# A change to a kernel

A Trainium2 kernel in raw Bass. Each change is traced through the code before it is run; then its result is given, and at the end why.

## The inputs

From the reference program:

~~~python
D_MODEL = 2048
BATCH = 1
SEQ = 256
DEPTH = 1
CTX_LEN = 256
GRID_W = 64
A_HEADS = 8
A_DK = 128
A_DV = 128
A_WIDTH = A_HEADS * A_DK
B_WIDTH = 1024
CONV_W = 3
D_FF = 5632
CHUNK = 64
EPS = 1e-6
REC_COLS = 4 * A_WIDTH
IN_COLS = REC_COLS + A_WIDTH + 3 * B_WIDTH + 2 * D_MODEL
N_META = 16
BLOCK_Q = 128
SB_HEADS = 8
SB_HEAD_DIM = 128
SB_WIDTH = SB_HEADS * SB_HEAD_DIM
DIFF_HEADS = 8
DIFF_QK_DIM = 64
DIFF_V_DIM = 2 * DIFF_QK_DIM
DIFF_QK_WIDTH = DIFF_HEADS * 2 * DIFF_QK_DIM
DIFF_WIDTH = DIFF_HEADS * DIFF_V_DIM
MIX_WIDTH = SB_WIDTH + DIFF_WIDTH
IN_SIZES = (SB_WIDTH, SB_WIDTH, SB_WIDTH, SB_WIDTH,
            DIFF_QK_WIDTH, DIFF_QK_WIDTH, DIFF_WIDTH, DIFF_WIDTH)
IN_WIDTH = 4 * SB_WIDTH + 2 * DIFF_QK_WIDTH + 2 * DIFF_WIDTH
ROPE_THETA = 500000.0
ROT_DIM = DIFF_QK_DIM // 4
RMS_EPS = 1e-6
SUBLN_EPS = 1e-5
_drawn_inputs = setup_inputs
def setup_inputs(seed=0):
    out = dict(first_inputs(seed))
    for name, value in second_inputs(seed + 1).items():
        if name != "x":
            out[name + "_2"] = value
    return out
def setup_inputs(seed=0):
    import zlib
    import numpy as np
    out = dict(_drawn_inputs(seed))
    spreads = {}
    factors = {'ctx': 8.0,
     'c_ctx': 8.0,
     'norm1_g': 6.082,
     'lb_raw': 8.0,
     'a_norm_g': 8.0,
     'norm2_g': 8.0,
     'ffn_db': 8.0,
     'norm_w_2': 3.953,
     'q_norm_w_2': 8.0,
     'k_norm_w_2': 7.693,
     'lambda_q1_2': 4.045,
     'lambda_k1_2': 2.941,
     'subln_w_2': 8.0}
    for name, (base, spread) in spreads.items():
        noise = np.random.default_rng([zlib.crc32(name.encode()), seed]).standard_normal(out[name].shape)
        drawn = base * np.exp(spread * noise) if base else spread * noise
        out[name] = __import__('jax').numpy.asarray(drawn.astype(out[name].dtype))
    for name, factor in factors.items():
        out[name] = (out[name] * factor).astype(out[name].dtype)
    return out
~~~

## The kernel

This version passes the check below. Parts that the changes do not touch are left out, as marked.

~~~python
from contextlib import ExitStack
import numpy as np
import concourse.bass as bass
from concourse import mybir
F32 = mybir.dt.float32
F32R = mybir.dt.float32r
U32 = mybir.dt.uint32
ACT = mybir.ActivationFunctionType
ALU = mybir.AluOpType
AX = mybir.AxisListType
P = 128
D = 2048
KD = D // P
T = 256
HEADS = 8
FF = 5632 // P
NMETA = 16
TA = T + NMETA
GRID = 64
EPS = 1e-6
SUBLN_EPS = 1e-5
LAM_INIT = 0.8 - 0.6
LEVELS = 8
NEG = -1e30
DT = 11
DH = 6
PHASES = [
# ... lines 28 to 37 left out
UNIT0, PROD0 = {}, {}
_u = _s = 0
for _n, _it, _k in PHASES:
    UNIT0[_n], PROD0[_n] = _u, _s
# ... lines 42 to 44 left out
ITERS = {n: it for n, it, _ in PHASES}
KINDS = {n: k for n, _, k in PHASES}
VCOLS = {}
# ... lines 48 to 53 left out
NVEC = _o
CCOLS = {}
# ... lines 56 to 60 left out
SBQ = ((0, 0, T), (T, T - P - NMETA, P + NMETA), (2 * T - P + NMETA, T - NMETA, NMETA))
SBW = sum(w for _, _, w in SBQ)
# ... lines 63 to 69 left out
CHAIN = {"v_rec": 7, "v_mix": 22, "v_merge": 4, "v_up": 16, "v_attn": 22, "a_mix": 3, "a_attn": 4}
class Chain:
    def __init__(self, eng, sem):
        self.eng, self.sem, self.base, self.n, self.start = eng, sem, 0, 0, 0
    def enter(self, i, per):
        self.per, self.n, self.start = per, 0, self.base + i * per
    def leave(self, iters, name):
        assert self.n == self.per, f"CHAIN {name} {self.n}"
        self.base += iters * self.per
        self.n, self.start = 0, self.base
    def link(self, ins):
        self.n += 1
        ins.then_inc(self.sem, 1)
        self.eng.wait_ge(self.sem, self.start + self.n)
    def mark(self, ins):
        self.n += 1
        ins.then_inc(self.sem, 1)
    def wait(self):
        self.eng.wait_ge(self.sem, self.start + self.n)
    def wait_but_last(self):
        self.eng.wait_ge(self.sem, self.start + self.n - 1)
    def straight(self):
        self.base = self.base + self.n
        self.n, self.start = 0, self.base
def build(nc, xct, metat, crow, vec, con1, con2, wts, wdown, park, outt):
    ctx = ExitStack()
    with ctx:
        base = 16512
        def at(name, kb, shape, dt=F32):
            return nc.alloc_sbuf_tensor_at(name, shape, dt, offset=base + int(kb * 1024))
        def sem(name):
            return ctx.enter_context(nc.semaphore(name))
        RAW = at("raw", 0, [P, 4, 16, P])
        HI = at("hi", 32, [P, 2, 16, P], F32R)
        LO = at("lo", 48, [P, 2, 16, P], F32R)
        HX = at("hx", 64, [P, 4, KD, T], F32R)
        YAB = at("yab", 96, [P, 4, HEADS, T], F32R)
        XC = at("xc", 128, [P, 2, KD, T])
        SQ1 = at("sq1", 160, [P, 2, 4, 2, T])
        SS1 = at("ss1", 194, [P, 2, T])
        CS32 = at("cs32", 56, [P, KD, 32])
        ROW = at("row", 58, [P, 2, 4 * P])
        RS1 = at("rs1", 176, [P, 2, T])
        N1 = at("n1", 178, [P, 2, 2, T])
        FG = at("fg", 144, [P, 2, HEADS, T])
        VT = at("vt", 160, [P, 2, HEADS * P])
        ST = at("st", 168, [P, 2, HEADS, P])
        QF = at("qf", 176, [P, HEADS, T])
        MRG = at("mrg", 144, [P, 2, KD, T], F32R)
        X1 = at("x1", 128, [P, KD, T])
        SH = at("sh", 96, [P, FF, T], F32R)
        SL = at("sl", 140, [P, FF, T], F32R)
        XF = at("xf", 64, [P, KD, T])
        U2 = at("u2", 96, [P, 2, KD, TA], F32R)
        MIX = at("mix", 130, [P, 2, 2 * HEADS, T], F32R)
# ... lines 125 to 127 left out
        VEC = at("vec", cbase, [P, NVEC])
        MODV = at("modv", cbase + 2.75, [P, 6 * KD, 2])
        AM1 = at("am1", cbase + 3.5, [P, KD, 2])
        AM2 = at("am2", cbase + 3.625, [P, KD])
        LBV = at("lbv", cbase + 3.6875, [P, 3, 16])
        CS = at("cs", cbase + 3.875, [P, KD, 2])
        ONESR = at("onesr", cbase + 4.0, [P, P])
        SMALL = at("small", cbase + 4.5, [P, 32])
        SG = at("sg", 128, [P, 2, 2, T])
        FC = at("fc", 132, [P, 2, T])
        EXC = at("exc", 136, [P, 2, T])
        KDT = at("kdt", 138, [P, 4, P])
        VS = at("vs", 140, [P, 2, T])
        VCT = at("vct", 142, [P, 2, P])
        SGQ = at("sgq", 143, [P, T])
        ONE = at("one", 184, [P, T])
        CROW = at("crow_all", 185, [P, D])
        CROWB = at("crow_b", 176, [P, D])
        CGATE = at("cgate", 160, [P, D])
        AR = at("ar", 128, [P, 4, T])
        TT0 = at("tt0", 132, [P, 3, T])
        QK = at("qk", 135, [P, 4, T])
        QLA = at("qla", 139, [P, 2, 2, T])
        KS = at("ks", 143, [P, T])
        TT1 = at("tt1", 184, [P, 3, P])
        QLB = at("qlb", 185.5, [P, 1, 2, T])
        ON = at("on", 187.5, [P, 2, P])
        YT = at("yt", 188.5, [P, T])
        SC = at("sc", 189.5, [P, 2, T])
        QS = at("qs", 191.5, [P, 2, T])
        GS = at("gs", 193.5, [P, T])
        SGG = at("sgg", 194.5, [P, T])
        UP = at("up", 195.5, [P, T + 8])
        SCB = at("scb", cbase + 4.625, [P, T])
        GA = at("ga", 184, [P, T])
        GB = at("gb", 185, [P, T])
# ... lines 164 to 166 left out
        ZERO = at("zero", 196.25, [P, T])
        RS2 = at("rs2", 187, [P, T])
        N2 = at("n2", 188, [P, 8, T])
        AT = at("at", 184, [P, 6, GRID + 2])
        CV = at("cv", 185.75, [P, T])
# ... lines 172 to 174 left out
        RSF = at("rsf", 190, [P, T])
        METT = at("mett", 80, [P, KD, NMETA])
        METB = at("metb", 81, [P, KD, NMETA])
        SQM = at("sqm", 82, [P, KD, NMETA])
        SQMS = at("sqms", 83, [P, NMETA])
        RTOK = at("rtok", 184, [P, TA])
        SGB = at("sgb", 185.25, [P, T])
        SGD = at("sgd", 186.25, [P, T])
        a0 = 80
        DQK = at("dqk", a0, [P, 2, TA])
        DN = at("dn", a0 + 2.125, [P, 2, TA])
        DR = at("dr", a0 + 4.25, [P, 2, TA])
        DV = at("dv", a0 + 6.375, [P, TA])
        DVT = at("dvt", a0 + 7.4375, [P, 3, P])
        SV = at("sv", a0 + 8.9375, [P, TA])
        SVT = at("svt", a0 + 10, [P, 3, P])
        SQF = at("sqf", a0 + 11.5, [P, T])
        GSB = at("gsb", a0 + 13.5625, [P, T])
        GDF = at("gdf", a0 + 14.5625, [P, T])
        b0 = 162 + NC2 / 256
        SS = at("ss", b0, [P, 2, P + NMETA + TA])
        WTS = at("wts", b0 + 3.25, [P, SBW])
        ZS = at("zs", b0 + 4.875, [P, SBW])
        LZ = at("lz", b0 + 6.5, [P, SBW])
        AZ = at("az", b0 + 8.125, [P, SBW])
        SKF = at("skf", b0 + 9.75, [P, 3 * P])
        MT = at("mt", b0 + 11.25, [P, T])
        OD = at("od", b0 + 12.25, [P, T])
        RSD = at("rsd", b0 + 13.25, [P, T])
        ONEP = at("onep", b0 + 14.25, [P, P])
        ON128 = at("on128", b0 + 14.75, [P, P])
        ATS = at("ats", b0 + 15.25, [P, 24])
        OUTS = at("outs", 80, [P, KD, T])
        ACC = ctx.enter_context(nc.psum_tensor("acc", [P, 4, 512], F32))
        AUX = ctx.enter_context(nc.psum_tensor("aux", [P, 4, 512], F32))
        raw_full = [sem(f"raw_full{i}") for i in range(4)]
        hi_half, lo_half = sem("hi_half"), sem("lo_half")
        mm_half = sem("mm_half")
        bank_free = sem("bank_free")
        v_chain, a_chain = sem("v_chain"), sem("a_chain")
# ... lines 215 to 221 left out
        n1_ready, h1_aff, hx_ready = sem("n1_ready"), sem("h1_aff"), sem("hx_ready")
# ... lines 223 to 249 left out
        def vc(name, j=0, n=1):
            o = VCOLS[name][0] + j
            return VEC[:, o:o + n]
        def vcd(name, j):
            return VEC[:, bass.ds(VCOLS[name][0] + j, 1)]
        def c1(name):
            o, w = CCOLS[name]
            return CON1[:, o:o + w]
        def c2(name):
            o, w = C2COLS[name]
            return CON2[:, o:o + w]
        def unit(ph, i, p):
            L = len(KINDS[ph])
            return UNIT0[ph] + i * L + p, UNIT0[ph] // 4 + i * (L // 4) + p // 4
        def prod_index(ph, i, p):
            k = KINDS[ph]
            n = p - k[:p].count("m")
            return PROD0[ph] + i * (len(k) - k.count("m")) + n
        def used(ph, i, p):
            return 2 * (unit(ph, i, p)[0] - UNIT0["rec"])
        def halves(ph):
            return ((0, DH), (DH, DT)) if ph == "down" else ((0, 8), (8, 16))
        block = ctx.enter_context(nc.Block())
        @block.sync
        def _(sp):
            def load(ph, i, p, first=False):
                u, u4 = unit(ph, i, p)
                if ph == "mod1" or first:
                    if not (ph == "mod1" and first):
                        sp.wait_ge(mm_half, 2 * (u - 3))
                else:
                    sp.wait_ge(lo_half, used(ph, i, p) - 6)
                if ph == "down":
                    src = wdown[bass.ds(u - UNIT0[ph], 1)].rearrange("a p t n -> (a p) t n")
                    sp.dma_start(RAW[:, p % 4, 0:DT, :], src).then_inc(raw_full[p % 4], 16)
                else:
                    w = u if UNIT0[ph] < UNIT0["down"] else u - 64
                    src = wts[bass.ds(w, 1)].rearrange("a p t n -> (a p) t n")
                    sp.dma_start(RAW[:, p % 4, :, :], src).then_inc(raw_full[p % 4], 16)
            sp.dma_start(VEC[:], vec).then_inc(in_vec, 16)
            sp.dma_start(XC[:], xct).then_inc(in_x, 16)
            for p in range(4):
                load("mod1", 0, p, True)
            sp.dma_start(CROW[:], crow.broadcast_to([P, D])).then_inc(in_crow, 16)
            sp.dma_start(CON1[:], con1).then_inc(in_con, 16)
            with sp.Fori(1, ITERS["mod1"]) as i:
                for p in range(4):
                    load("mod1", i, p)
            for p in range(len(KINDS["rec"])):
                load("rec", 0, p, p < 4)
            with sp.Fori(1, ITERS["rec"]) as i:
                for p in range(len(KINDS["rec"])):
                    load("rec", i, p)
            for ph, iters, kinds in PHASES[2:4]:
                with sp.Fori(0, iters) as i:
                    for p in range(len(kinds)):
                        load(ph, i, p)
            sp.wait_ge(ya_ready, 1 + HEADS)
            sp.dma_start(X1[:], xct[:, 0]).then_inc(in_x1, 16)
            with sp.Fori(0, ITERS["out"]) as i:
                for p in range(8):
                    load("out", i, p)
            with sp.Fori(0, ITERS["up"]) as i:
                for p in range(4):
                    load("up", i, p)
            with sp.Fori(0, ITERS["down"]) as i:
                for p in range(8):
                    load("down", i, p)
            with sp.Fori(0, ITERS["attn"]) as i:
                for p in range(8):
                    load("attn", i, p)
            with sp.Fori(0, ITERS["proj"]) as i:
                for p in range(4):
                    load("proj", i, p)
        @block.gpsimd
        def _(pool):
            pool.wait_ge(crow_set, 1)
            pool.dma_start(park[:, 0:KD // 2, :].rearrange("p k t -> p (k t)"), CROW[:]).then_inc(crow_out, 16)
            pool.wait_ge(bank_free, PROD0["mix"])
            nc.gpsimd.memset(AR[:, 1:4:2, :], 1.0).then_inc(hd_ones, 1)
            with pool.Fori(1, ITERS["mix"]) as i:
                pool.wait_ge(bank_free, PROD0["mix"])
                pool.wait_ge(qs_ready, i)
                nc.gpsimd.memset(AR[:, 1:4:2, :], 1.0).then_inc(hd_ones, 1)
            pool.wait_ge(crow_out, 16)
            pool.wait_ge(qs_ready, HEADS)
            pool.dma_start(CROWB[:], park[:, 0:KD // 2, :].rearrange("p k t -> p (k t)")).then_inc(in_crowb, 16)
            pool.wait_ge(in_crowb, 16)
            pool.wait_ge(bank_free, PROD0["up"])
            pool.dma_start(park, X1[:]).then_inc(x1_out, 16)
            pool.wait_ge(x1_out, 16)
            pool.wait_ge(mm_half, 2 * PROD0["down"])
            pool.dma_start(XF[:], park).then_inc(in_x1b, 16)
            pool.dma_start(METT[:], metat.rearrange("(k p) t -> p k t", p=P)).then_inc(in_meta, 16)
            pool.wait_ge(mm_half, 2 * PROD0["attn"])
            pool.dma_start(CON2[:], con2).then_inc(in_con2, 16)
            with pool.Fori(0, ITERS["proj"]) as i:
                for p in range(4):
                    pool.wait_ge(bank_free, prod_index("proj", i, p) + 1)
                    dst = outt[bass.ds(4 * i + p, 1)].rearrange("a p t -> (a p) t")
                    pool.dma_start(dst, OUTS[:, bass.ds(4 * i + p, 1), :].rearrange("p a t -> p (a t)")).then_inc(out_done, 16)
            pool.wait_ge(x1_out, 16)
            pool.wait_ge(out_done, 16 * KD)
        @block.scalar
        def _(act):
            A = nc.scalar
# ... lines 356 to 358 left out
            def hi(ph, i, p):
                L = len(KINDS[ph])
                if p < L and KINDS[ph][p] == "m":
                    return
                q, slot = prod_index(ph, i, p), prod_index(ph, 0, p) % 2
                act.wait_ge(raw_full[p % 4], 16 * (unit(ph, i, p)[1] + 1))
                for h, (a, b) in enumerate(halves(ph) if p < L else ((0, 8), (8, 16))):
                    need = 2 if ph == "down" and p == L else h + 1
                    act.wait_ge(mm_half, 2 * (q - 2) + need)
                    A.activation(HI[:, slot, a:b, :], RAW[:, p % 4, a:b, :], ACT.Copy).then_inc(hi_half, 1)
            def done(ph, i, p):
                act.wait_ge(mm_half, 2 * prod_index(ph, i, p) + 2)
            def tables(name):
                A.preload_act_table_set(name)
            LOGEXP, SIGMOID, SILU = "natural_log_exp_and_others", "sigmoid_and_others", "silu_and_others"
# ... lines 374 to 385 left out
            def rows(i):
                done("mod1", i, 3)
                if i >= 2:
                    act.wait_ge(col_mm, i - 1)
                A.activation(ROW[:, i % 2, :], ACC[:, i % 4, :], ACT.Copy).then_inc(bank_free, 4)
            act.wait_ge(sq1_read, 4)
            rows(0)
            act.wait_ge(in_crow, 16)
# ... lines 394 to 400 left out
            def affine(j):
                act.wait_ge(n1_ready, j + 1)
                for s in range(2):
                    ins = A.activation(N1[:, j % 2, s, :], N1[:, j % 2, s, :], ACT.Identity,
                                       bias=MODV[:, j, s:s + 1], scale=AM1[:, j, s:s + 1])
                ins.then_inc(h1_aff, 1)
            for i in range(1, ITERS["mod1"] + 1):
                if i < ITERS["mod1"]:
                    rows(i)
                affine(2 * i - 2)
                affine(2 * i - 1)
            hi("rec", 0, 0)
            tables(SIGMOID)
            with act.Fori(0, ITERS["rec"]) as i:
                for d in (0, 1):
                    hi("rec", i, 2 * d + 2)
                    done("rec", i, 2 * d)
                    act.wait_ge(bank_free, prod_index("rec", i, 2 * d) - 3)
                    A.activation(SG[:, d].rearrange("p s t -> p (s t)"), ACC[:, d, :], ACT.Sigmoid).then_inc(gate_sig, 1)
                hi("rec", i, 6)
                act.wait_ge(kd_tr, 1 + i + 1)
                A.activation(KDT[:].rearrange("p a b -> p (a b)"), AUX[:, 0, :], ACT.Copy).then_inc(kdt_ready, 1)
                hi("rec", i, 8)
                done("rec", i, 6)
                act.wait_ge(bank_free, prod_index("rec", i, 0))
                A.activation(SGQ[:], ACC[:, 3, 0:T], ACT.Sigmoid).then_inc(gate_sig, 1)
                act.wait_ge(s_mm, 1 + i + 1)
                A.activation(ST[:, :, bass.ds(i, 1), :].rearrange("p s a d -> p s (a d)"),
                             AUX[:, 2, 0:2 * P].rearrange("p (s d) -> p s d", s=2), ACT.Copy).then_inc(s_ready, 1)
            GSIG = 3 * HEADS
            def mix_norm(i):
                act.wait_ge(o_mm, 1 + i + 1)
                for t in range(2):
                    ins = A.activation(ON[:, t, :], AUX[:, 3, t * P:(t + 1) * P], ACT.Square,
                                       accum_out=SMALL[:, 4 + t:5 + t])
                ch.link(ins)
                ch.link(A.activation(SMALL[:, 6:8], SMALL[:, 4:6], ACT.Ln, scale=1.0 / P, bias=SMALL[:, 0:1]))
                ch.link(A.activation(SMALL[:, 8:10], SMALL[:, 6:8], ACT.Exp, scale=-0.5))
                A.activation(SMALL[:, 10:12], SMALL[:, 8:10], ACT.Copy).then_inc(o_rstd, 1)
            def mix_head(i, peeled):
                f = FG[:, :, bass.ds(i, 1), :].rearrange("p d a t -> p d (a t)")
# ... lines 442 to 450 left out
                A.activation(TT0[:, 0:2, :], f, ACT.Copy)
                A.activation(TT0[:, 2, :], f[:, 0, :], ACT.Copy).then_inc(hd_init, 1)
                hi("mix", i, 2)
                if not peeled:
# ... lines 455 to 521 left out
                def high(a, b):
                    for k in range(a, b):
                        A.activation(U2[:, 0, k, NMETA:TA], XF[:, k, :], ACT.Identity, scale=AM1[:, k, 0:1]).then_inc(u2_high, 1)
# ... lines 525 to 547 left out
            def second_norm():
                act.wait_ge(ss3_mm, 1 + KD + 1)
                A.activation(RTOK[:, 0:NMETA], AUX[:, 2, 0:NMETA], ACT.Ln, bias=SMALL[:, 0:1])
                A.activation(RSF[:], AUX[:, 0, 0:T], ACT.Ln, bias=SMALL[:, 0:1])
                ch.link(A.activation(RTOK[:, NMETA:TA], AUX[:, 1, 0:T], ACT.Ln, bias=SMALL[:, 22:23]))
                A.activation(RTOK[:], RTOK[:], ACT.Exp, scale=-0.5).then_inc(rs4_done, 1)
                A.activation(RSF[:], RSF[:], ACT.Exp, scale=-0.5).then_inc(rs3_done, 1)
                ch.straight()
            GSIG = GSIG + HEADS + 2 * KD
# ... lines 557 to 609 left out
        def _(pe):
            for one in (kd_tr, v_tr, s_mm, o_mm, ss2_mm, ss3_mm, d_sc, dv_tr, d_av, b_z, bv_tr, b_av):
                pe.sem_inc(one, 1)
            def mm(*a, **k):
                return pe.matmul(*a, **k)
            def prod(ph, i, p, xh, xl, out, groups=None, bank_wait=None, between=None,
                     inputs=None, each=1, needs=None):
                q, slot = prod_index(ph, i, p), prod_index(ph, 0, p) % 2
                if bank_wait is None:
                    pe.wait_ge(bank_free, q - 3)
                elif bank_wait is not False:
                    pe.wait_ge(bank_free, bank_wait)
                n = halves(ph)[1][1]
                for h, (a, b) in enumerate(halves(ph)):
                    if h and between:
                        between()
                    pe.wait_ge(lo_half, used(ph, i, p) + h + 1)
                    for k in range(a, b):
                        if needs and k in needs:
                            pe.wait_ge(inputs, needs[k])
                        elif inputs and not needs and k % 4 == 0:
                            pe.wait_ge(inputs, each * (k // 4 + 1))
                        first, last = groups(k) if groups else (k == 0, k == n - 1)
                        o = out(k)
                        mm(o, HI[:, slot, k, :], xh(k), start=first, stop=False)
                        mm(o, HI[:, slot, k, :], xl(k), start=False, stop=False)
                        ins = mm(o, LO[:, slot, k, :], xh(k), start=False, stop=last)
                    ins.then_inc(mm_half, 1)
            def rows(i, p):
                u, u4 = unit("mod1", i, p)
                pe.wait_ge(raw_full[p], 16 * (u4 + 1))
                for k in range(KD):
                    j = 32 * (k % 4)
                    ins = mm(ACC[j:j + 32, i % 4, p * P:(p + 1) * P], CS32[:, k, :], RAW[:, p, k, :], start=k < 4,
                             stop=k >= KD - 4, tile_position=(0, j))
                ins.then_inc(mm_half, 2)
            def turns(i):
                pe.wait_ge(bank_free, 4 * i + 4)
                if i >= 2:
                    pe.wait_ge(am1_ready, i - 1)
                for p in range(4):
                    ins = mm(AUX[:, 1 + i % 2, 2 * p:2 * p + 2], ROW[:, i % 2, p * P:(p + 1) * P], vc("sel", 0, 2), start=True, stop=True)
                ins.then_inc(col_mm, 1)
            pe.wait_ge(c_silu, 1)
            for i in range(ITERS["mod1"]):
                for p in range(4):
                    if i >= 4 and p == 0:
                        pe.wait_ge(bank_free, 4 * (i - 3))
                    rows(i, p)
                    if i == 0 and p == 3:
                        pe.wait_ge(sq1_read, 4)
                        mm(AUX[:, 0, :], ONESR[:], SS1[:].rearrange("p s t -> p (s t)"), start=True, stop=True).then_inc(ss1_mm, 1)
                    if i > 0 and p == 0:
                        turns(i - 1)
            turns(ITERS["mod1"] - 1)
            with pe.Fori(0, ITERS["rec"]) as i:
                xch, xcl = (lambda k: HX[:, 0:3:2, k, :]), (lambda k: HX[:, 1:4:2, k, :])
                for p in range(3):
                    prod("rec", i, 2 * p, xch, xcl, lambda k: ACC[:, p, :].rearrange("p (s t) -> p s t", s=2),
                         inputs=hx_ready if p == 0 else None, each=4)
                def turns():
                    pe.wait_ge(kd_ready, i + 1)
                    pe.wait_ge(kdt_ready, 1 + i)
                    for d in range(2):
                        for t in range(2):
                            ins = pe.transpose(AUX[:, 0, (2 * d + t) * P:(2 * d + t + 1) * P], EXC[:, d, t * P:(t + 1) * P], c1("ident"))
                    ins.then_inc(kd_tr, 1)
                    pe.wait_ge(bank_free, prod_index("rec", i, 4) + 1)
                    pe.wait_ge(vt_ready, 1 + i)
                    for s in range(2):
                        for t in range(2):
                            ins = pe.transpose(AUX[:, 1, (2 * s + t) * P:(2 * s + t + 1) * P], VS[:, s, t * P:(t + 1) * P], c1("ident"))
                    ins.then_inc(v_tr, 1)
# ... lines 683 to 688 left out
                    for t in range(2):
                        ins = mm(AUX[:, 2, d * P:(d + 1) * P], KDT[:, 2 * d + t, :], VCT[:, t, :], start=t == 0, stop=t == 1)
                ins.then_inc(s_mm, 1)
            pe.wait_ge(s_ready, 1 + HEADS)
            def ql(l):
                return QLB[:, 0] if l % 3 == 2 else QLA[:, l % 3]
            def mix_level(i, l):
                pe.wait_ge(ql_ready, 8 * i + l + 1)
                pe.wait_ge(tile_read, 9 * i + (l if l > 1 else 0))
                q, k = ql(l)[:, 0, :], ql(l)[:, 1, :]
                for t in range(2):
                    far = t if l < LEVELS - 1 else 1 - t
                    ins = mm(AUX[:, l % 2, t * P:(t + 1) * P], k[:, t * P:(t + 1) * P], q[:, far * P:(far + 1) * P],
                             start=True, stop=True)
                ins.then_inc(tile_mm, 1)
            def mix_same(i):
                pe.wait_ge(ks_ready, i + 1)
                pe.wait_ge(ya_ready, i)
                for t in range(2):
                    ins = mm(AUX[:, 2, t * P:(t + 1) * P], KS[:, t * P:(t + 1) * P], QK[:, 0, t * P:(t + 1) * P], start=True, stop=True)
                ins.then_inc(tile_mm, 1)
            def mix_outputs(i):
                pe.wait_ge(tile_read, 9 * i + 9)
                pe.wait_ge(qs_ready, i + 1)
                pe.wait_ge(on_ready, i)
                for t in range(2):
                    o = AUX[:, 3, t * P:(t + 1) * P]
                    for s in range(2):
                        mm(o, SC[:, s, t * P:(t + 1) * P], VT[:, s, bass.ds(i * P, P)], start=s == 0, stop=False)
                    for d in range(2):
                        ins = mm(o, QS[:, d, t * P:(t + 1) * P], ST[:, d, bass.ds(i, 1), :].rearrange("p a d -> p (a d)"),
                                 start=False, stop=d == 1)
                ins.then_inc(o_mm, 1)
            def mix_turn(i, last=False):
                pe.wait_ge(on_ready, i + 1)
                if not last:
                    pe.wait_ge(tile_read, 9 * i + 10)
                for t in range(2):
                    ins = pe.transpose(AUX[:, 2, T + t * P:T + (t + 1) * P], ON[:, t, :], c1("ident"))
                ins.then_inc(on_tr, 1)
# ... lines 729 to 746 left out
            def merge_columns(i, peeled=False):
                xh, xl = (lambda k: HX[:, 0, k, :]), (lambda k: HX[:, 1, k, :])
                for jj in range(4):
# ... lines 750 to 759 left out
                    prod("merge", i, p + 2, lambda k: YAB[:, 2 - 2 * (k // 8), k % 8, :], lambda k: YAB[:, 3 - 2 * (k // 8), k % 8, :],
                         lambda k: ACC[:, (b + 2) % 4, (1 - k // 8) * T:(2 - k // 8) * T], lambda k: (k % 8 == 0, k % 8 == 7),
                         between=(lambda: pe.wait_ge(ya_ready, 1 + HEADS)) if first else None)
            merge_columns(0, True)
            pe.wait_ge(zero_set, 1)
# ... lines 765 to 768 left out
                def squares(n):
                    pe.wait_ge(sq2_done, 1 + 4 * i + n + 1)
                    mm(AUX[:, 0, 0:T], ONESR[:], SQ2[:, n % 2, :], start=False, stop=False).then_inc(ss2_mm, 1)
# ... lines 772 to 783 left out
            with pe.Fori(0, ITERS["down"]) as i:
                def squares(n):
                    pe.wait_ge(zero_set, 2)
                    pe.wait_ge(sq3_done, 1 + 2 * i + n + 1)
                    pe.wait_ge(sq3f_done, 1 + 2 * i + n + 1)
                    for m in range(2):
                        ins = mm(AUX[:, m, 0:T], ONESR[:], SQ3[:, n % 2, m, :], start=False, stop=False)
                    ins.then_inc(ss3_mm, 1)
                for jj in range(2):
                    for q in range(4):
# ... lines 794 to 797 left out
                        prod("down", i, p, lambda k: SH[:, DT * q + k, :], lambda k: SL[:, DT * q + k, :],
                             lambda k: ACC[:, jj, 0:T], lambda k: (q == 0 and k == 0, q == 3 and k == DT - 1),
                             bank_wait=u - 4 if q == 0 else False,
                             between=(lambda: squares(jj - 1)) if q == 1 else None)
            def last_squares():
                pe.wait_ge(sq3_done, 1 + KD)
                pe.wait_ge(sq3f_done, 1 + KD)
                pe.wait_ge(sqm_sum, 1)
                mm(AUX[:, 2, 0:NMETA], ONESR[:], SQMS[:], start=True, stop=True)
                for m in range(2):
                    ins = mm(AUX[:, m, 0:T], ONESR[:], SQ3[:, 1, m, :], start=False, stop=True)
                ins.then_inc(ss3_mm, 1)
            def attn_head(i, peeled):
                def proj(p, meta, between=None, inputs=None, needs=None):
                    a = 0 if meta else NMETA
                    prod("attn", i, p, lambda k: U2[:, 0, k, a:TA], lambda k: U2[:, 1, k, a:TA],
                         lambda k: ACC[:, p % 4, 0:TA - a], between=between, inputs=inputs, needs=needs)
                def tokens_major(src, bank):
                    for n, (a, w) in enumerate(((0, P), (P, P), (2 * P, NMETA))):
                        ins = pe.transpose(AUX[0:w, bank, n * P:(n + 1) * P], src[:, a:a + w], c1("ident"))
                    return ins
# ... lines 819 to 851 left out
                def turns():
                    if peeled:
                        pe.wait_ge(lam_exp, 1)
                    pe.wait_ge(d_w, i + 1)
                    q1 = P + NMETA
                    for n, a in enumerate((q1 + P, 0, q1)):
                        pe.transpose(AUX[:, 3, n * P:(n + 1) * P], SS[:, 0, a:a + P], c1("ident"))
                    for n, a in enumerate((P, q1 + 2 * P)):
                        ins = pe.transpose(AUX[0:NMETA, 0, n * P:(n + 1) * P], SS[:, 0, a:a + NMETA], c1("ident"))
                    ins.then_inc(d_wtr, 1)
# ... lines 862 to 893 left out
        def _(dve):
            V = nc.vector
# ... lines 896 to 899 left out
            def lo(ph, i, p, only=(0, 1)):
                L = len(KINDS[ph])
                if p < L and KINDS[ph][p] == "m":
                    return
                s, slot = prod_index(ph, i, p) - ROWS1, prod_index(ph, 0, p) % 2
                for h in only:
                    a, b = (halves(ph) if p < L else ((0, 8), (8, 16)))[h]
                    dve.wait_ge(hi_half, 2 * s + h + 1)
                    V.tensor_tensor(LO[:, slot, a:b, :], RAW[:, p % 4, a:b, :], HI[:, slot, a:b, :].bitcast(F32),
                                    ALU.subtract).then_inc(lo_half, 1)
            def done(ph, i, p):
                dve.wait_ge(mm_half, 2 * prod_index(ph, i, p) + 2)
            def mod_unit(ph, i, p, col, row):
                dve.wait_ge(raw_full[p % 4], 16 * (unit(ph, i, p)[1] + 1))
                w = RAW[:, p % 4].rearrange("p k n -> p (k n)")
                V.scalar_tensor_tensor(w, w, 1.0, row[:], ALU.mult, ALU.mult,
                                       accum_out=MODV[:, bass.ds(col, 1), 0:1].rearrange("p a b -> p (a b)")
                                       ).then_inc(lo_half, 2)
            def split_small(dst_hi, dst_lo, src, ready=None):
                link(V.tensor_copy(dst_hi, src))
                ins = V.tensor_tensor(dst_lo, src, dst_hi.bitcast(F32), ALU.subtract)
                return ins
# ... lines 922 to 933 left out
            V.tensor_tensor(LBV[:, 0, :], r0, LBV[:, 2, :], ALU.subtract)
            V.tensor_tensor(LBV[:, 1, :], r1, LBV[:, 2, :], ALU.subtract).then_inc(lb_max, 1)
            dve.wait_ge(c_sig, 1)
            V.tensor_tensor(CS32[:, :, 0:2], CS[:], vc("c", 0, 2 * KD).rearrange("p (k s) -> p k s", s=2), ALU.mult).then_inc(c_silu, 1)
            dve.wait_ge(lb_exp, 1)
            link(V.tensor_tensor(LBV[:, 2, :], LBV[:, 0, :], LBV[:, 1, :], ALU.add))
# ... lines 940 to 943 left out
            def columns(i):
                dve.wait_ge(col_mm, i + 1)
                at2 = lambda t: t[:, 2 * i:2 * i + 2, :]
                acc = lambda n: AUX[:, 1 + i % 2, 0:8].rearrange("p (j n s) -> p n j s", j=2, n=2)[:, n]
                per = lambda t: t.unsqueeze(2).broadcast_to([P, 2, 2])
                V.tensor_tensor(at2(MODV), acc(0), per(vc("bmod", 2 * i, 2)), ALU.add)
                link(V.tensor_tensor(at2(AM1), acc(1), per(AM2[:, 2 * i:2 * i + 2]), ALU.add))
                V.tensor_tensor(at2(AM1), at2(AM1), per(vc("norm1", 2 * i, 2)), ALU.mult).then_inc(am1_ready, 1)
            def normed(j):
                V.tensor_tensor(N1[:, j % 2], XC[:, :, j, :], RS1[:], ALU.mult).then_inc(n1_ready, 1)
            def inputs(j):
                dve.wait_ge(h1_aff, j + 1)
                hh, hl = HX[:, 0:3:2, j, :], HX[:, 1:4:2, j, :]
                link(V.tensor_copy(hh, N1[:, j % 2]))
                V.tensor_tensor(hl, N1[:, j % 2], hh.bitcast(F32), ALU.subtract).then_inc(hx_ready, 1)
                dve.wait_ge(hx_ready, j + 1)
            for g in range(4):
                dve.wait_ge(sq1_done, g + 1)
# ... lines 962 to 975 left out
            V.tensor_tensor(CROW[:], CROW[:], CGATE[:], ALU.mult).then_inc(crow_set, 1)
            dve.wait_ge(crow_set, 1)
            for i in range(1, ITERS["mod1"]):
                columns(i)
                normed(2 * i)
                inputs(2 * i - 1)
                normed(2 * i + 1)
                inputs(2 * i)
            lo("rec", 0, 0)
            inputs(KD - 1)
            ch.straight()
            with dve.Fori(0, ITERS["rec"]) as i:
                ch.enter(i, CHAIN["v_rec"])
                def head(t, d):
                    return t[:, d, bass.ds(i, 1), :].rearrange("p a t -> p (a t)")
                def gate(d):
                    dve.wait_ge(gate_sig, 3 * i + d + 1)
                    l0 = LBV[:, 0, bass.ds(HEADS * d + i, 1)]
                    l1 = LBV[:, 1, bass.ds(HEADS * d + i, 1)]
                    mark(V.tensor_scalar(head(FG, d), SG[:, d, 0, :], l1, l0, ALU.mult, ALU.add))
                    V.tensor_scalar(FC[:, d, :], SG[:, d, 1, :], l1, l0, ALU.mult, ALU.add).then_inc(bank_free, 1)
                m = lambda n: mod_unit("rec", i, 2 * n + 1, 2 * KD + 4 * i + n, CROW)
                m(0)
                lo("rec", i, 2)
                gate(0)
                m(1)
                lo("rec", i, 4)
                gate(1)
                ch.wait()
                dve.wait_ge(bank_free, prod_index("rec", i, 2) + 1)
# ... lines 1006 to 1024 left out
                dve.wait_ge(gate_sig, 3 * i + 3)
                V.tensor_tensor(QF[:, bass.ds(i, 1), :].rearrange("p a t -> p (a t)"), ACC[:, 3, 0:T], SGQ[:],
                                ALU.mult).then_inc(bank_free, 1)
            ch.leave(ITERS["rec"], "v_rec")
            GSIG = 3 * HEADS
            link(V.memset(UP[:], 0.0))
            ch.straight()
            dve.wait_ge(vt_ready, 1 + HEADS)
            dve.wait_ge(s_mm, 1 + HEADS)
            dve.wait_ge(bank_free, PROD0["mix"])
            dve.wait_ge(lo_half, used("mix", 0, 0))
            dve.wait_ge(crow_out, 16)
            link(V.tensor_tensor(MODV[:, 2 * KD:4 * KD, 0], MODV[:, 2 * KD:4 * KD, 0], vc("bmod", 2 * KD, 2 * KD), ALU.add))
            ch.straight()
            def mix_on(i):
                dve.wait_ge(o_rstd, i + 1)
                mark(V.tensor_scalar(ON[:, 0, :], AUX[:, 3, 0:P], SMALL[:, 10:11], None, ALU.mult))
                V.tensor_scalar(ON[:, 1, :], AUX[:, 3, P:T], SMALL[:, 11:12], None, ALU.mult).then_inc(on_ready, 1)
            def mix_ya(i):
                x = lambda d: YAB[:, d, bass.ds(i, 1), :].rearrange("p a t -> p (a t)")
                dve.wait_ge(on_tr, i + 1)
                link(V.scalar_tensor_tensor(YT[:], AUX[:, 2, T:2 * T], vc("anorm"), GS[:], ALU.mult, ALU.mult))
                split_small(x(0), x(1), YT[:]).then_inc(ya_ready, 1)
            SC4 = SC[:].rearrange("p s (t n) -> p (s t) n", t=2)
            def tile_copy(i, n):
# ... lines 1050 to 1056 left out
                if n == LEVELS:
                    V.tensor_copy(SC4[:, 1:3, :], AUX[:, 1, 0:T].rearrange("p (t n) -> p t n", t=2)).then_inc(tile_read, 1)
                    return
                dve.wait_ge(o_mm if n == 0 else tile_read, free)
                m = c1("masks")[:, n * P:(n + 1) * P].bitcast(U32).unsqueeze(1).broadcast_to([P, 2, P])
                bank = 2 if n == 0 else (n - 1) % 2
# ... lines 1063 to 1212 left out
                    def tap(r, c):
                        return AT[:, r:r + 4, c:c + GRID], vcd("dw", FF * (3 * r + c) + j)
# ... lines 1215 to 1252 left out
                def low(a, b):
                    for k in range(a, b):
                        dve.wait_ge(u2_high, k + 1)
                        V.scalar_tensor_tensor(U2[:, 1, k, NMETA:TA], XF[:, k, :], AM1[:, k, 0:1],
                                               U2[:, 0, k, NMETA:TA].bitcast(F32), ALU.mult, ALU.subtract).then_inc(u2_ready, 1)
# ... lines 1258 to 1293 left out
            def second_norm():
                dve.wait_ge(u2_ready, KD)
                V.tensor_copy(U2[:, 0, :, 0:NMETA], METB[:]).then_inc(met_ready, 1)
                dve.wait_ge(met_ready, 1)
                V.tensor_tensor(U2[:, 1, :, 0:NMETA], METB[:], U2[:, 0, :, 0:NMETA].bitcast(F32), ALU.subtract).then_inc(met_ready, 1)
                V.memset(ONEP[:], 1.0)
                V.memset(ON128[:], 1.0 / P).then_inc(at_const, 1)
                V.memset(WTS[:], 0.0)
                link(V.memset(SKF[:], 0.0))
                ch.straight()
            def attn_lambda():
                dve.wait_ge(lam_exp, 1)
                link(V.tensor_tensor(SMALL[:, 18:19], SMALL[:, 16:17], SMALL[:, 17:18], ALU.subtract))
                link(V.tensor_scalar(SMALL[:, 19:20], SMALL[:, 18:19], LAM_INIT, None, ALU.add))
# ... lines 1308 to 1311 left out
                def take(p, dst, n):
                    done("attn", i, p)
                    V.tensor_tensor(dst, ACC[:, p % 4, 0:n], RTOK[:, TA - n:TA], ALU.mult).then_inc(bank_free, 1)
                def mixed(g):
                    o = lambda s: MIX[:, s, bass.ds(2 * i + 1 - g, 1), :].rearrange("p a t -> p (a t)")
                    split_small(o(0), o(1), MT[:]).then_inc(mix_ready, 1)
# ... lines 1318 to 1417 left out
            def put(i, p):
                done("proj", i, p)
                V.tensor_tensor(OUTS[:, bass.ds(4 * i + p, 1), :].rearrange("p a t -> p (a t)"), ACC[:, p, 0:T], XF[:, bass.ds(4 * i + p, 1), :].rearrange("p a t -> p (a t)"),
                                ALU.add).then_inc(bank_free, 1)
# ... lines 1422 to 1455 left out
def kernel(**inputs):
# ... lines 1457 to 1460 left out
    def blocks(v):
        return np.ascontiguousarray(v.reshape(-1, P).T)
    def units(w):
        k, n = w.shape
        return w.reshape(k // P, P, n // P, P).transpose(2, 1, 0, 3)
# ... lines 1466 to 1488 left out
    wts = np.stack(order)
# ... lines 1490 to 1496 left out
    vec = np.concatenate([
# ... lines 1498 to 1500 left out
        blocks(np.tile(g["q_norm_w_2"][0], 2)), blocks(np.tile(g["k_norm_w_2"][0], 2)), blocks(g["subln_w_2"][0]),
# ... lines 1502 to 1509 left out
    args = [nc.dram_tensor(n, a.shape, F32, kind="ExternalInput").ap() for n, a in arrays.items()]
    args.append(nc.dram_tensor("park", (P, KD, T), F32, kind="Internal").ap())
    args.append(nc.dram_tensor("outt", (KD, P, T), F32, kind="ExternalOutput").ap())
# ... lines 1513 to 1516 left out
~~~

## The check

Each version is built for the chip and then run in the instruction-level simulator with its race detector on. The run must end, and the outputs must be finite and agree with the reference within bounds. A version can fail by a data race, a semaphore race, a deadlock, NaN or inf, wrong values, a read of memory that it has not written, or a refusal by the build. The simulator fills memory that was never written with NaN and refuses most reads of bytes that still belong to an earlier tile. The race detector takes semaphore waits and drains, with what follows from them, as order. Queue order serves between TensorE's matmuls and transposes, except in the row-tile case below; on another engine it does not order a compute instruction's write after an earlier compute instruction's read, whatever the distance. It also counts as data races, when nothing orders them, two engines on one PSUM bank and 32-partition quadrant, reads included; two matmuls from different row tiles of one tiling mode into one bank and quadrant; and two Pool instructions in which different Q7 cores both read or both write the same 16 partitions, the cores being counted from each operand's start partition. A wait on an engine's compute instruction covers its earlier compute instructions. Most reads of SBUF or PSUM bytes last written under another tensor's name are refused, padding included.

## Change 1, to the kernel above

~~~diff
--- before.py
+++ after.py
@@ -107,8 +107,9 @@
         XC = at("xc", 128, [P, 2, KD, T])
         SQ1 = at("sq1", 160, [P, 2, 4, 2, T])
         SS1 = at("ss1", 194, [P, 2, T])
-        CS32 = at("cs32", 56, [P, KD, 32])
-        ROW = at("row", 58, [P, 2, 4 * P])
+        RAWX = at("rawx", 48, [P, 2, 16, P])
+        CS32 = at("cs32", 182, [P, KD, 32])
+        ROW = at("row", 168, [P, 2, 4 * P])
         RS1 = at("rs1", 176, [P, 2, T])
         N1 = at("n1", 178, [P, 2, 2, T])
         FG = at("fg", 144, [P, 2, HEADS, T])
@@ -208,6 +209,7 @@
         ACC = ctx.enter_context(nc.psum_tensor("acc", [P, 4, 512], F32))
         AUX = ctx.enter_context(nc.psum_tensor("aux", [P, 4, 512], F32))
         raw_full = [sem(f"raw_full{i}") for i in range(4)]
+        raw_early = [sem(f"raw_early{i}") for i in range(2)]
         hi_half, lo_half = sem("hi_half"), sem("lo_half")
         mm_half = sem("mm_half")
         bank_free = sem("bank_free")
@@ -269,16 +271,13 @@
             return 2 * (unit(ph, i, p)[0] - UNIT0["rec"])
         def halves(ph):
             return ((0, DH), (DH, DT)) if ph == "down" else ((0, 8), (8, 16))
+        def row_bank(i):
+            return (AUX, ACC)[i % 2][:, 3, :]
         block = ctx.enter_context(nc.Block())
         @block.sync
         def _(sp):
-            def load(ph, i, p, first=False):
+            def fetch(ph, i, p):
                 u, u4 = unit(ph, i, p)
-                if ph == "mod1" or first:
-                    if not (ph == "mod1" and first):
-                        sp.wait_ge(mm_half, 2 * (u - 3))
-                else:
-                    sp.wait_ge(lo_half, used(ph, i, p) - 6)
                 if ph == "down":
                     src = wdown[bass.ds(u - UNIT0[ph], 1)].rearrange("a p t n -> (a p) t n")
                     sp.dma_start(RAW[:, p % 4, 0:DT, :], src).then_inc(raw_full[p % 4], 16)
@@ -286,17 +285,29 @@
                     w = u if UNIT0[ph] < UNIT0["down"] else u - 64
                     src = wts[bass.ds(w, 1)].rearrange("a p t n -> (a p) t n")
                     sp.dma_start(RAW[:, p % 4, :, :], src).then_inc(raw_full[p % 4], 16)
+            def load(ph, i, p):
+                if ph == "mod1":
+                    sp.wait_ge(mm_half, 2 * (unit(ph, i, p)[0] - 3))
+                else:
+                    sp.wait_ge(lo_half, used(ph, i, p) - 6)
+                fetch(ph, i, p)
             sp.dma_start(VEC[:], vec).then_inc(in_vec, 16)
             sp.dma_start(XC[:], xct).then_inc(in_x, 16)
             for p in range(4):
-                load("mod1", 0, p, True)
+                fetch("mod1", 0, p)
             sp.dma_start(CROW[:], crow.broadcast_to([P, D])).then_inc(in_crow, 16)
             sp.dma_start(CON1[:], con1).then_inc(in_con, 16)
+            for s in range(2):
+                sp.dma_start(RAWX[:, s, :, :], wts[UNIT0["rec"] + 2 * s]).then_inc(raw_early[s], 16)
             with sp.Fori(1, ITERS["mod1"]) as i:
                 for p in range(4):
                     load("mod1", i, p)
-            for p in range(len(KINDS["rec"])):
-                load("rec", 0, p, p < 4)
+            for p, done_by in ((4, 28), (1, 29), (6, 30), (3, 31)):
+                sp.wait_ge(mm_half, 2 * (done_by + 1))
+                fetch("rec", 0, p)
+            for p, used_up in ((5, 8), (7, 10)):
+                sp.wait_ge(lo_half, used_up)
+                fetch("rec", 0, p)
             with sp.Fori(1, ITERS["rec"]) as i:
                 for p in range(len(KINDS["rec"])):
                     load("rec", i, p)
@@ -387,7 +398,7 @@
                 done("mod1", i, 3)
                 if i >= 2:
                     act.wait_ge(col_mm, i - 1)
-                A.activation(ROW[:, i % 2, :], ACC[:, i % 4, :], ACT.Copy).then_inc(bank_free, 4)
+                A.activation(ROW[:, i % 2, :], row_bank(i), ACT.Copy).then_inc(bank_free, 4)
             act.wait_ge(sq1_read, 4)
             rows(0)
             act.wait_ge(in_crow, 16)
@@ -409,11 +420,19 @@
                     rows(i)
                 affine(2 * i - 2)
                 affine(2 * i - 1)
-            hi("rec", 0, 0)
+                if i <= 2:
+                    act.wait_ge(raw_early[i - 1], 16)
+                    for a, b in ((0, 8), (8, 16)):
+                        A.activation(HI[:, i - 1, a:b, :], RAWX[:, i - 1, a:b, :], ACT.Copy).then_inc(hi_half, 1)
+            act.sem_inc(raw_full[0], 16)
+            act.sem_inc(raw_full[2], 16)
             tables(SIGMOID)
-            with act.Fori(0, ITERS["rec"]) as i:
+            def rec_head(i, peeled):
+                if peeled:
+                    hi("rec", i, 4)
                 for d in (0, 1):
-                    hi("rec", i, 2 * d + 2)
+                    if not peeled:
+                        hi("rec", i, 2 * d + 2)
                     done("rec", i, 2 * d)
                     act.wait_ge(bank_free, prod_index("rec", i, 2 * d) - 3)
                     A.activation(SG[:, d].rearrange("p s t -> p (s t)"), ACC[:, d, :], ACT.Sigmoid).then_inc(gate_sig, 1)
@@ -427,6 +446,9 @@
                 act.wait_ge(s_mm, 1 + i + 1)
                 A.activation(ST[:, :, bass.ds(i, 1), :].rearrange("p s a d -> p s (a d)"),
                              AUX[:, 2, 0:2 * P].rearrange("p (s d) -> p s d", s=2), ACT.Copy).then_inc(s_ready, 1)
+            rec_head(0, True)
+            with act.Fori(1, ITERS["rec"]) as i:
+                rec_head(i, False)
             GSIG = 3 * HEADS
             def mix_norm(i):
                 act.wait_ge(o_mm, 1 + i + 1)
@@ -613,7 +635,7 @@
             def mm(*a, **k):
                 return pe.matmul(*a, **k)
             def prod(ph, i, p, xh, xl, out, groups=None, bank_wait=None, between=None,
-                     inputs=None, each=1, needs=None):
+                     lo_at=None, inputs=None, each=1, needs=None):
                 q, slot = prod_index(ph, i, p), prod_index(ph, 0, p) % 2
                 if bank_wait is None:
                     pe.wait_ge(bank_free, q - 3)
@@ -623,7 +645,7 @@
                 for h, (a, b) in enumerate(halves(ph)):
                     if h and between:
                         between()
-                    pe.wait_ge(lo_half, used(ph, i, p) + h + 1)
+                    pe.wait_ge(lo_half, (used(ph, i, p) if lo_at is None else lo_at) + h + 1)
                     for k in range(a, b):
                         if needs and k in needs:
                             pe.wait_ge(inputs, needs[k])
@@ -640,7 +662,7 @@
                 pe.wait_ge(raw_full[p], 16 * (u4 + 1))
                 for k in range(KD):
                     j = 32 * (k % 4)
-                    ins = mm(ACC[j:j + 32, i % 4, p * P:(p + 1) * P], CS32[:, k, :], RAW[:, p, k, :], start=k < 4,
+                    ins = mm(row_bank(i)[j:j + 32, p * P:(p + 1) * P], CS32[:, k, :], RAW[:, p, k, :], start=k < 4,
                              stop=k >= KD - 4, tile_position=(0, j))
                 ins.then_inc(mm_half, 2)
             def turns(i):
@@ -651,22 +673,38 @@
                     ins = mm(AUX[:, 1 + i % 2, 2 * p:2 * p + 2], ROW[:, i % 2, p * P:(p + 1) * P], vc("sel", 0, 2), start=True, stop=True)
                 ins.then_inc(col_mm, 1)
             pe.wait_ge(c_silu, 1)
+            xch, xcl = (lambda k: HX[:, 0:3:2, k, :]), (lambda k: HX[:, 1:4:2, k, :])
+            def early(k):
+                pe.wait_ge(hx_ready, k + 1)
+                for s in range(2):
+                    if k % 8 == 0:
+                        pe.wait_ge(lo_half, 2 * s + k // 8 + 1)
+                    o = ACC[:, s, :].rearrange("p (s t) -> p s t", s=2)
+                    mm(o, HI[:, s, k, :], xch(k), start=k == 0, stop=False)
+                    mm(o, HI[:, s, k, :], xcl(k), start=False, stop=False)
+                    ins = mm(o, LO[:, s, k, :], xch(k), start=False, stop=k == KD - 1)
+                    if k == KD - 1:
+                        ins.then_inc(mm_half, 2)
             for i in range(ITERS["mod1"]):
                 for p in range(4):
-                    if i >= 4 and p == 0:
-                        pe.wait_ge(bank_free, 4 * (i - 3))
+                    if i >= 2 and p == 0:
+                        pe.wait_ge(bank_free, 4 * (i - 1))
                     rows(i, p)
                     if i == 0 and p == 3:
                         pe.wait_ge(sq1_read, 4)
                         mm(AUX[:, 0, :], ONESR[:], SS1[:].rearrange("p s t -> p (s t)"), start=True, stop=True).then_inc(ss1_mm, 1)
                     if i > 0 and p == 0:
                         turns(i - 1)
+                    if i >= 3 and p % 2:
+                        early(2 * (i - 3) + p // 2)
+            early(10)
             turns(ITERS["mod1"] - 1)
-            with pe.Fori(0, ITERS["rec"]) as i:
-                xch, xcl = (lambda k: HX[:, 0:3:2, k, :]), (lambda k: HX[:, 1:4:2, k, :])
-                for p in range(3):
+            for k in range(11, KD):
+                early(k)
+            def rec_head(i, peeled):
+                for p in range(2 if peeled else 0, 3):
                     prod("rec", i, 2 * p, xch, xcl, lambda k: ACC[:, p, :].rearrange("p (s t) -> p s t", s=2),
-                         inputs=hx_ready if p == 0 else None, each=4)
+                         lo_at=4 if peeled else None)
                 def turns():
                     pe.wait_ge(kd_ready, i + 1)
                     pe.wait_ge(kdt_ready, 1 + i)
@@ -689,6 +727,9 @@
                     for t in range(2):
                         ins = mm(AUX[:, 2, d * P:(d + 1) * P], KDT[:, 2 * d + t, :], VCT[:, t, :], start=t == 0, stop=t == 1)
                 ins.then_inc(s_mm, 1)
+            rec_head(0, True)
+            with pe.Fori(1, ITERS["rec"]) as i:
+                rec_head(i, False)
             pe.wait_ge(s_ready, 1 + HEADS)
             def ql(l):
                 return QLB[:, 0] if l % 3 == 2 else QLA[:, l % 3]
@@ -976,16 +1017,19 @@
             V.tensor_tensor(CROW[:], CROW[:], CGATE[:], ALU.mult).then_inc(crow_set, 1)
             dve.wait_ge(crow_set, 1)
             for i in range(1, ITERS["mod1"]):
+                inputs(2 * i - 1)
                 columns(i)
                 normed(2 * i)
-                inputs(2 * i - 1)
                 normed(2 * i + 1)
+                if i <= 2:
+                    for h, (a, b) in enumerate(((0, 8), (8, 16))):
+                        dve.wait_ge(hi_half, 2 * (i - 1) + h + 1)
+                        V.tensor_tensor(LO[:, i - 1, a:b, :], RAWX[:, i - 1, a:b, :], HI[:, i - 1, a:b, :].bitcast(F32),
+                                        ALU.subtract).then_inc(lo_half, 1)
                 inputs(2 * i)
-            lo("rec", 0, 0)
             inputs(KD - 1)
             ch.straight()
-            with dve.Fori(0, ITERS["rec"]) as i:
-                ch.enter(i, CHAIN["v_rec"])
+            def rec_head(i, peeled):
                 def head(t, d):
                     return t[:, d, bass.ds(i, 1), :].rearrange("p a t -> p (a t)")
                 def gate(d):
@@ -995,11 +1039,15 @@
                     mark(V.tensor_scalar(head(FG, d), SG[:, d, 0, :], l1, l0, ALU.mult, ALU.add))
                     V.tensor_scalar(FC[:, d, :], SG[:, d, 1, :], l1, l0, ALU.mult, ALU.add).then_inc(bank_free, 1)
                 m = lambda n: mod_unit("rec", i, 2 * n + 1, 2 * KD + 4 * i + n, CROW)
+                if peeled:
+                    lo("rec", i, 4)
                 m(0)
-                lo("rec", i, 2)
+                if not peeled:
+                    lo("rec", i, 2)
                 gate(0)
                 m(1)
-                lo("rec", i, 4)
+                if not peeled:
+                    lo("rec", i, 4)
                 gate(1)
                 ch.wait()
                 dve.wait_ge(bank_free, prod_index("rec", i, 2) + 1)
@@ -1025,7 +1073,12 @@
                 dve.wait_ge(gate_sig, 3 * i + 3)
                 V.tensor_tensor(QF[:, bass.ds(i, 1), :].rearrange("p a t -> p (a t)"), ACC[:, 3, 0:T], SGQ[:],
                                 ALU.mult).then_inc(bank_free, 1)
-            ch.leave(ITERS["rec"], "v_rec")
+            rec_head(0, True)
+            ch.straight()
+            with dve.Fori(1, ITERS["rec"]) as i:
+                ch.enter(i - 1, CHAIN["v_rec"])
+                rec_head(i, False)
+            ch.leave(ITERS["rec"] - 1, "v_rec")
             GSIG = 3 * HEADS
             link(V.memset(UP[:], 0.0))
             ch.straight()
~~~

### Trace

1. Hunks in order.
 - Layout: adds `RAWX` at 48 KiB, moves `CS32` 56→182 and `ROW` 58→168.
 - Semaphores: adds `raw_early[0..1]`. Adds `row_bank(i)`: AUX bank 3 for even i, ACC bank 3 for odd i.
 - sync: `load` is split into `fetch`/`load`; two `RAWX` DMAs; the first rec loads go in order 4,1,6,3,5,7.
 - scalar: `rows` reads `row_bank`; `HI` slots 0 and 1 are filled from `RAWX` at i=1,2; `sem_inc` of 16 on `raw_full[0]` and `[2]`; head 0 is peeled.
 - tensor: `lo_at`, `early(k)` into ACC banks 0 and 1, bank wait `4*(i-1)`, head 0 peeled.
 - vector: `inputs(2i-1)` moves first, `LO` slots are made at i=1,2, head 0 is peeled, the chain is entered with i-1.

2. Sizes. `normed(2*i+1)` reaches j=15 and `KD`=16, so `ITERS["mod1"]`=8, with 32 units; `UNIT0["rec"]`=`PROD0["rec"]`=32, since each row unit adds 2 to `mm_half` and each row adds 4 to `bank_free`. In rec, p=0,2,4,6 are products and the odd p are `mod_unit`.

3. Bytes of the moved buffers. `CS32` is 16·32·4 = 2 KiB: 182–184, between `N1` (178–182) and `ONE` (184). `QF` (176–184) covers it, but the vector engine writes `QF` after `gate_sig`, which follows `done("rec",...)` and so every row matmul. `ROW` is 4 KiB: 168–172, inside `SQ1` slot 1 (168–176). Could `rows(0)` overwrite squares still to be summed? `act.wait_ge(sq1_read, 4)` stands immediately before `rows(0)`, and four groups are all of them, as the PE read of `SS1` after the same count confirms. `CGATE` ends at 168. `ST` (168–176) is written after `s_mm`, later on PE than `turns(7)`. The fill of `CS32` columns 2–31 is in left-out lines (constants) and follows the name.

4. `RAWX` is 16 KiB at 48–64, exactly `LO`. Each half is read by ACT, then `hi_half` rises, then `V.tensor_tensor(LO[:, i - 1, a:b, :], RAWX[:, i - 1, a:b, :], HI...)` reads and writes the same addresses element by element. Half 1 of `RAWX` keeps its name until its own instruction. Later PE reads use the name `LO`. Nothing printed occupies 48–64 before the DMA, `CS32` and `ROW` having left. The source `wts[32 + 2s]` is [P,16,P], the units p=0 and p=2, since w=u there.

5. Row banks. `rows(i)` for i≥2 waits `bank_free >= 4*(i-1)`: at i=2 that is 4, so ACT has emptied AUX bank 3 of row 0; at i=7, 24, so row 5 has left ACC bank 3. `turns` uses AUX 1 and 2, the norm sum uses AUX 0, and `early` uses ACC 0 and 1. A `start` in rows clears only its own bank, so the open groups in ACC 0/1 keep their bits. All row matmuls are in row tile 0 with different column tiles, so no two row tiles meet. The operand `row_bank(i)[j:j+32, ...]` is a partition slice starting at 0/32/64/96, matching the column tile.

6. Can PE deadlock in `early`? It needs `hx_ready >= k+1`.
 - i=3, p=1: `early(0)` needs `inputs(0)`, fed by `affine(0)` in ACT trip 1, after row 1.
 - i=5, p=1: `early(4)` needs `inputs(4)`: ACT trip 3, `affine(4)`, `normed(4)` in vector trip 2, `columns(2)`, `turns(2)` in PE trip 3. All lie before PE trip 5.
 - i=5, p=3: `early(5)` needs `affine(5)`, ACT trip 3, and `inputs(5)`, first in vector trip 3.
 - i=7: `early(8)` needs `affine(8)`, ACT trip 5; `early(9)` the same trip.
 - `early(10)` stands before `turns(7)`. It needs `affine(10)`, ACT trip 6, `normed(10)` in vector trip 5 and `columns(5)`, thus `turns(5)` from PE trip 6. It does not need `turns(7)`.
 - `early(11)` to `early(15)` follow; `columns(7)` is fed by `turns(7)`, already issued.
 No cycle.

7. Vector order. Does the move of `inputs` break `N1`? `normed(2i)` reuses slot 0 after `inputs(2i-2)`, and `normed(2i+1)` reuses slot 1 after `inputs(2i-1)`; each `inputs` ends with `dve.wait_ge(hx_ready, j + 1)`, which orders write after read. In trip 1 the vector waits `hi_half >= 1` after issuing `normed(3)`; ACT trip 1 needs only `normed(0)` and `normed(1)`, so that closes. In trip 2 ACT needs `normed(2)`, `normed(3)` from trip 1.

8. `lo_half` values. Early: 1,2 for slot 0, 3,4 for slot 1. `early` waits `2*s + k//8 + 1`: 1,3 at k=0 and 2,4 at k=8. Peeled `lo("rec",0,4)` gives 5,6, and `lo_at=4` waits 5 and 6. `m(0)` gives 8, `m(1)` 10, which is the old value at that point, so left-out counts continue unchanged.

9. `mm_half`: rows end at 64; `early(15)` gives 66, then 68. Peeled `hi("rec",0,4)` has q=34, slot 0, waits 65 and 66: slot 0's last matmul. `hi` for p=6 waits 67 and 68: slot 1. The later `LO` overwrite is ordered through `hi_half`.

10. RAW slots. Fetch p=4 waits 58 (unit 28 finished, slot 0), p=1 waits 60, p=6 waits 62, p=3 waits 64. p=5 waits `lo_half` 8, after `m(0)` on slot 1; p=7 waits 10, after `m(1)` on slot 3. `load("rec",1,0)` waits 16−6=10 and p=4 was consumed at 6; p=1 waits 12, after p=5.

11. `raw_full[0]`: 128 from mod1, +16 by ACT, +16 by fetch 4 = 160; `hi("rec",0,4)` waits 16·10=160. `raw_full[2]` likewise for p=6. Could the unordered pair meet a wait early? On `raw_full[0]` the last PE wait, 128, passed before `mm_half` 58, on `raw_full[2]` before 62, and ACT's increment follows `rows(7)`, which waited for unit 31. No wait of 144 remains on these two, and 160 needs every increment. `raw_full[1]` and `[3]` reach 144, as `mod_unit` asks.

12. Peeled PE: product 34 into ACC 2 waits `bank_free` 31; product 35 into ACC 3 waits 32, all rows read. ACT writes `SG` over `XC` only after `done("rec",0,0)`, value 66, which follows `hx_ready` 16 and so all reads of `XC`. `FG` over `XC` follows `gate_sig`.

13. Chain: `ch.straight()` before the peel leaves n=0; the peel counts its own links, `straight` advances the base, `enter(i - 1, 7)` starts at that base for i=1, and `leave(7, ...)` closes seven trips. Local names such as `head` and `turns` now live inside `rec_head`; the printed later code defines its own.

14. Weighing: nothing failing was found. The riskiest new access is `RAWX` sharing bytes with `LO`, closed by `dve.wait_ge(hi_half, 2 * (i - 1) + h + 1)` for each half; next is the mixed `raw_full` count, closed by the wait for 160. What remains uncertain lies in left-out setup lines. The forecast is that the version passes.

Verdict before the run: it passes the check (chance of passing: 84 in 100).

### Result

The version passed the check.

## Why change 1 passed

A near version deadlocked:

~~~text
DeadlockException: Deadlock detected!
simulate(): machine quiescent with 45 timeline(s) still parked — deadlock:
  core 0 I-10833: parked on SemWait { wait: SyncWait { sync_type: semaphore, id: 108, ant_name: Some("mm_half"), wait_mode: sem_ge_reg, wait_value: None, wait_reg: Some("SP_tmp_197") }, receive_overhead_ns: 0 }
  core 0 I-1146: parked on SemWait { wait: SyncWait { sync_type: semaphore, id: 109, ant_name: Some("bank_free"), wait_mode: sem_ge_imm, wait_value: Some(64), wait_reg: None }, receive_overhead_ns: 35 }
[cut]
~~~

From that version to this one:

~~~diff
--- before.py
+++ after.py
@@ -1022,5 +1022,4 @@
                 normed(2 * i)
                 normed(2 * i + 1)
-                inputs(2 * i)
                 if i <= 2:
                     for h, (a, b) in enumerate(((0, 8), (8, 16))):
@@ -1028,4 +1027,5 @@
                         V.tensor_tensor(LO[:, i - 1, a:b, :], RAWX[:, i - 1, a:b, :], HI[:, i - 1, a:b, :].bitcast(F32),
                                         ALU.subtract).then_inc(lo_half, 1)
+                inputs(2 * i)
             inputs(KD - 1)
             ch.straight()
~~~

The weak spot is tensor trip 3. After `rows(3, 1)`, `early(0)` handles both slots. For s=1 its wait `2 * s + k // 8 + 1` is `lo_half` 3, which only the vector engine's trip 2 split gives.

In the passing order that split stands before `inputs(4)`. It needs `columns(2)`, fed by `turns(2)` after `rows(3, 0)`, and `hi_half` 3 and 4, which the scalar engine gives in trip 2 after `affine(3)`. All of that comes before `early(0)`.

The near version puts `inputs(2*i)` first. In trip 2, `inputs(4)` waits for `affine(4)`, in scalar trip 3 behind `rows(3)`. That waits for unit 15's `mm_half` 32, while the tensor queue stands in `early(0)` after unit 13, at 28. `lo_half` stays 2 and the cycle closes. Trip 1 survives the same order, because `affine(2)` needs no `early` call.

The message prints only two parked waits and does not name the cycle. They are likely bystanders: sync's `mm_half` load wait, and Pool's `bank_free` wait for `PROD0["mix"]`, 32+8·4=64. The cycle is derived from the code. The deciding rule also comes from the code: each engine's waits block whatever follows them in its program.

On a chip. No chip run of this version is shown, and a pass in the simulator leaves that open.

The trace in hindsight. The forecast was right. The outcome rests mainly on steps 6 to 8, but they leave the nearest risk half closed. Step 6 tests only `hx_ready`, then writes "No cycle", a true result. Step 8 lists the first waits as "1,3 at k=0" and never places 3 against the vector program. Step 7 checks `hi_half` and `normed`, not `inputs(4)` behind `early(0)`. Step 14 ranks the `RAWX` overlay highest, although the near fault was this ordering.

Recounted and holding: 160 on `raw_full[0]`, `mm_half` 66 and 68, `lo_half` 10 after `m(1)`, and the `bank_free` waits 4 to 24. Step 3's `CS32` fill and step 10's "after p=5" lean on left-out lines; the pass settles both for the checker.

To carry over. When products are issued early among another phase's work, trace every semaphore of the first early call, including the last slot's wait. Confirm that its producer does not stand behind a wait that needs a later instruction of the consuming engine.
